# A change to a kernel

A Trainium2 kernel in raw Bass. Each change is traced through the code before it is run; then its result is given, and at the end why.

## The inputs

From the reference program:

~~~python
D_MODEL = 2048
BATCH = 1
SEQ = 256
DEPTH = 1
DEC_BATCH = 8
DEC_SEQ = 1
PAST_LEN = 2048
PAGE_SIZE = 128
D_MIX = D_MODEL
D_CONF = D_MIX // 2
D_LRU = D_MIX - D_CONF
N_CONF_GROUPS = 8
N_LRU_HEADS = 8
LRU_HEAD_DIM = D_LRU // N_LRU_HEADS
CONF_KERNEL = 31
LRU_CONV = 4
LRU_C = 8.0
N_GROUPS = 4
EXPERTS_PER_GROUP = 8
N_EXPERTS = N_GROUPS * EXPERTS_PER_GROUP
TOP_K = 2
D_EXPERT = D_MODEL // 4
D_PLE = 256
EPS = 1e-6
D_IN = 2 * D_CONF + 2 * D_LRU
kernel_name = "hybrid_conformer_rglru_hmoe_step"
~~~

The reference program's inputs, by name, type and shape:

~~~text
x_prompt: float32 [1, 256, 2048]
x_sample: float32 [8, 1, 2048]
state_conf_conv: float32 [1, 8, 30, 1024]
state_lru_conv: float32 [1, 8, 3, 1024]
state_lru_h: float32 [1, 8, 1024]
p_prompt: float32 [1, 1, 256, 256]
p_sample: float32 [1, 8, 1, 256]
norm1_g: float32 [1, 2048]
w_in: float32 [1, 2048, 4096]
b_in: float32 [1, 4096]
conf_dw_w: float32 [1, 31, 1024]
conf_dw_b: float32 [1, 1024]
conf_ln_g: float32 [1, 1024]
conf_ln_b: float32 [1, 1024]
lru_conv_w: float32 [1, 4, 1024]
lru_conv_b: float32 [1, 1024]
lru_wa: float32 [1, 8, 128, 128]
lru_ba: float32 [1, 8, 128]
lru_wx: float32 [1, 8, 128, 128]
lru_bx: float32 [1, 8, 128]
lru_lambda: float32 [1, 1024]
w_out: float32 [1, 2048, 2048]
norm2_g: float32 [1, 2048]
w_grp: float32 [1, 2048, 4]
b_grp: float32 [1, 4]
w_rt: float32 [1, 2048, 32]
b_rt: float32 [1, 32]
w_gate: float32 [1, 32, 2048, 512]
w_up: float32 [1, 32, 2048, 512]
w_down: float32 [1, 32, 512, 2048]
ple_norm_g: float32 [1, 2048]
w_ple: float32 [1, 256, 2048]
w_pg: float32 [1, 2048, 2048]
b_pg: float32 [1, 2048]
final_g: float32 [2048]
~~~

## The kernel

This version passes the check below. Parts that the changes do not touch are left out, as marked.

~~~python
import numpy as np
import concourse.bass as bass
from concourse import mybir
from concourse.alu_op_type import AluOpType as ALU
ACT = mybir.ActivationFunctionType
F32 = mybir.dt.float32
I32 = mybir.dt.int32
U32 = mybir.dt.uint32
AX = mybir.AxisListType.X
D = 2048
SEQ = 256
NB = 8
TOK = SEQ + NB
DC = 1024
CK = 31
LK = 4
E = 32
NG = 4
EG = E // NG
F = D // 4
DP = 256
EPS = 1e-6
P = 128
KD = D // P
TC = DC // P
ROWS = [P, P, NB]
# ... lines 27 to 33 left out
WIN = 64
NSLOT = 2 * TOK
XW = NSLOT + WIN
HALF = NSLOT // 2
# ... lines 38 to 40 left out
V_N1, V_PN, V_BIN, V_BPG, V_DWB, V_LNG, V_LNB = 248, 264, 280, 312, 328, 336, 344
V_LW, V_LB, V_BA, V_BX, V_LAM, V_H0 = 352, 384, 392, 400, 408, 416
NV = 480
GROUP_COL = [0, 256, 512, 768, 2048, 2560, 3072, 3584]
UW = CK - 1 + TOK
LW = LK - 1 + TOK
CT_IN, CT_OUT, CT_PLE, CT_PG = 0, 32, 48, 64
def build(nc, a, o):
    top = [((nc.sbuf_base + 31) // 32) * 32]
    def region(size):
        at = top[0]
        top[0] += size
        assert top[0] <= nc.sbuf_usable_end, (top[0], nc.sbuf_usable_end)
        return at
    def place(name, shape, dt, at):
        return nc.alloc_sbuf_tensor_at(name, shape, dt, offset=at)
    def sem(name):
        return nc.alloc_semaphore(name)
    r_ring = region(NS * 8192)
    r_h = region(3 * 8192)
# ... lines 61 to 67 stand in the diff
    at = r_big + TC * UW * 4
    mix = place("mix", [P, KD, TOK], F32, at)
    stage = place("stage", [P, 2, DC], F32, at)
    lstage = place("lstage", [P, DC], F32, at + 8192)
    vrow = place("vrow", [P, 4, P], F32, at + 12288)
    ptmp = place("ptmp", [P, 240], F32, at + 14336)
    at += KD * TOK * 4
    L = place("L", [P, TC, LW], F32, at)
# ... lines 76 to 78 left out
    br = place("br", [P, NG + E], F32, at)
    at += 160
# ... lines 81 to 91 stand in the diff
    R = place("R", [P, 4, TOK], F32, r_xs + 16640)
    I = place("I", [P, 2, TOK], F32, r_xs + 20864)
    sc_out = place("sc_out", [P, DC], F32, r_xs)
    sl_out = place("sl_out", [P, DC], F32, r_xs + 4096)
    sh_out = place("sh_out", [P, DC], F32, r_xs + 8192)
# ... lines 97 to 99 left out
    onehot = place("onehot", [P, 3, NSLOT], F32, r_xt)
# ... lines 101 to 107 left out
    at = r_const
    ident = place("ident", [P, P], F32, at)
    ones = place("ones", [P, P], F32, at + 512)
# ... lines 111 to 116 stand in the diff
    sg = place("sg", [P, TOK], F32, at + 9280)
    g2 = place("g2", [P, KD], F32, at + 10336)
    negc = place("negc", [P, TC], F32, at + 10400)
    ssum = place("ssum", [P, 4], F32, at + 10432)
    rstd = place("rstd", [P, 4], F32, at + 10464)
# ... lines 122 to 135 left out
    wts = rt("wts", [P, 2, 3])
    rowix = rt("rowix", [P, 2, 3], I32)
# ... lines 138 to 169 left out
    ps = nc.alloc_psum_tensor("ps", [P, 8, 512], F32)
    y_dram = nc.dram_tensor("y_sorted", (2 * XW, D), F32, kind="Internal").ap()
# ... lines 172 to 178 stand in the diff
    p_loaded = sem("p_loaded")
    fing_loaded = sem("fing_loaded")
    consts_ready = sem("consts_ready")
    iotas_ready = sem("iotas_ready")
    act_order = sem("act_order")
    dve_order = sem("dve_order")
# ... lines 185 to 191 stand in the diff
    xT_dve = sem("xT_dve")
    xT_act = sem("xT_act")
    state_turned = sem("state_turned")
    state_used = sem("state_used")
    acc_full = sem("acc_full")
# ... lines 197 to 222 left out
    h_added = sem("h_added")
    tail_turned = sem("tail_turned")
# ... lines 225 to 230 stand in the diff
    assigned = sem("assigned")
# ... lines 232 to 237 stand in the diff
    sort_act = sem("sort_act")
    pad_ready = sem("pad_ready")
# ... lines 240 to 242 left out
    expert_steps = ("window", "products", "silu", "gated", "turned", "hid", "down", "evac")
    main = {n: sem(f"main_{n}") for n in expert_steps}
    extra = {n: sem(f"extra_{n}") for n in expert_steps}
# ... lines 246 to 257 stand in the diff
    def chunk_view(n):
        if n < CH_IN:
# ... lines 260 to 310 left out
    def _(sp):
        def load(n):
            src, w = chunk_view(n)
            if n >= CH_PG0 and n - NS < CH_PG0:
                sp.wait_ge(*used_expert(E - 1, n - CH_PG0))
            elif n >= NS:
                sp.wait_ge(*used(n - NS))
            if w == 256:
                dst = ring[:, slot(n), :].rearrange("p (k h c) -> p k h c", c=w, h=2)
                for half in range(2):
                    sp.dma_start(dst[:, :, half, :], src[half]).then_inc(slot_loaded[slot(n)], 16)
# ... lines 322 to 329 stand in the diff
            s = slot(CH_FRONT + j)
            sp.wait_ge(*used(CH_FRONT + j - NS))
            sp.dma_start(ring[:, s:s + 1, :], expert_view(0, j)).then_inc(slot_loaded[s], 16)
        with sp.Fori(1, E) as e:
            for j in range(CH_EXP):
                sp.wait_ge(*used_expert(e - 1, j))
                s = slot(CH_FRONT + j)
                sp.dma_start(ring[:, s:s + 1, :], expert_view(e, j)).then_inc(slot_loaded[s], 16)
        sp.wait_ge(table_out, 16)
        n_over = sp.value_load(offs[0:1, 40:41], min_val=0, max_val=MAX_OVER)
        with sp.If(n_over > 0):
            sp.wait_ge(main["down"], E)
            with sp.Fori(0, n_over) as i:
                e = sp.value_load(ov_dram[bass.ds(i, 1), 0:1], min_val=0, max_val=E - 1)
# ... lines 344 to 351 stand in the diff
        pool.memset(ones[:, :], 1.0).then_inc(consts_ready, 1)
        pool.memset(U[:, :, 0:CK - 1], 0.0).then_inc(consts_ready, 1)
        pool.memset(L[:, :, 0:LK - 1], 0.0).then_inc(consts_ready, 1)
        pool.memset(zeros[:, :], 0.0).then_inc(zeros_ready, 1)
        pool.wait_ge(consts_ready, 4)
        pool.affine_select(out=ident[:, :], in_=ident[:, :], compare_op=ALU.not_equal, fill=1.0,
                           base=0, pattern=[[-1, P]], channel_multiplier=1).then_inc(consts_ready, 1)
        pool.dma_start(o["conf_sample"][0, :, 0:CK - 2, :], a["state_conf_conv"][0, :, 1:CK - 1, :])\
# ... lines 360 to 365 stand in the diff
                          .rearrange("(p r) (a b) -> p (r a) b", p=P, b=512),
                          zeros[:, :].unsqueeze(1).broadcast_to([P, FILL // P * 2, 512])).then_inc(y_out, 16)
        pool.wait_ge(tail_taken, 1)
        pool.dma_start(o["conf_prompt"][0, 0, :, :], sc_out[0:CK - 1, :]).then_inc(state_out, 16)
        pool.dma_start(o["conf_sample"][0, :, CK - 2, :], sc_out[CK - 1:CK - 1 + NB, :]).then_inc(state_out, 16)
        pool.wait_ge(tail_taken, 2)
        pool.dma_start(o["lru_prompt"][0, 0, :, :], sl_out[0:LK - 1, :]).then_inc(state_out, 16)
        pool.dma_start(o["lru_sample"][0, :, LK - 2, :], sl_out[LK - 1:LK - 1 + NB, :]).then_inc(state_out, 16)
        pool.wait_ge(tail_taken, 3)
        pool.dma_start(o["h_prompt"][0, :, :], sh_out[0:1, :]).then_inc(state_out, 16)
        pool.dma_start(o["h_sample"][0, :, :], sh_out[1:1 + NB, :]).then_inc(state_out, 16)
# ... lines 377 to 395 left out
        with pool.Fori(0, E, 2) as e2:
            for par in range(2):
                start = pool.value_load(offs[0:1, bass.ds(e2 + par, 1)], min_val=0, max_val=NSLOT)
                pool.wait_ge(main["evac"], 2 * (e2 + par) + 2)
# ... lines 400 to 404 left out
        with pool.If(n_over > 0):
            pool.sem_inc(over_free, 1)
            with pool.Fori(0, n_over) as i:
                start = pool.value_load(ov_dram[bass.ds(i, 1), 1:2], min_val=0, max_val=NSLOT)
                pool.wait_ge(extra["evac"], 2 * i + 2)
                pool.dma_start(rows_of(start + XW), ysb[:, 0, :]).then_inc(over_out, 16)
                pool.wait_ge(over_out, 16 * (i + 1))
                pool.sem_inc(over_free, 1)
# ... lines 413 to 427 stand in the diff
        def turn(out, src, r):
            if r == P:
                return pe.transpose(out, src, ident[:, :])
            return pe.matmul(out, src, ident[:, :], start=True, stop=True)
        def dense(n, chunk0, rhs, kt, wait_k=None):
# ... lines 433 to 436 left out
            for k in range(kt):
                if kt == KD:
                    ch, kk = chunk0 + k // 4, k % 4
                    w = ring[:, slot(ch), kk * 512 + (n % 4) * P:kk * 512 + (n % 4) * P + P]
                    first, done = n % 4 == 0 and kk == 0, n % 4 == 3 and kk == 3
                else:
                    ch = chunk0 + k
                    w = ring[:, slot(ch), (n - CT_PLE) * P:(n - CT_PLE + 1) * P]
                    first, done = n == CT_PLE, False
# ... lines 446 to 449 left out
                mm = pe.matmul(ps[:, n % 3, 0:TOK], w, rhs[:, k, :], start=(k == 0), stop=(k == kt - 1))
                if done and k < kt - 1:
                    mm.then_inc(chunk_used, 1)
            mm.then_inc(acc_full, 1)
        pe.wait_ge(consts_ready, 5)
        pe.wait_ge(rows_loaded, 16 * N_ROWS)
        widths = [P, 120, 104, P]
        c0 = 0
        for b in range(4):
            w = widths[b]
# ... lines 460 to 477 stand in the diff
                        pe.wait_ge(xT_dve, base + k // 2)
                    else:
# ... lines 480 to 488 stand in the diff
            pe.wait_ge(lconv_done, j + 1)
            if j >= 1:
# ... lines 491 to 493 left out
        def mean():
            pe.wait_ge(conv_done, TC)
            for j in range(TC):
                mm = pe.matmul(ps[:, 6, 0:TOK], ones[:, :], mix[:, j, :], start=(j == 0), stop=(j == TC - 1))
            mm.then_inc(mean_full, 1)
        def var(p):
            pe.wait_ge(sq_ready, 2 * p + 2)
            for j in range(2 * p, 2 * p + 2):
                mm = pe.matmul(ps[:, 7, 0:TOK], ones[:, :], sq[:, j % 2, :], start=(j == 0), stop=(j == TC - 1))
            mm.then_inc(sq_used, 1)
        def wait_xT(k):
            if k % 2 == 0:
                pe.wait_ge(xT_dve, k // 2 + 1)
            else:
# ... lines 508 to 513 stand in the diff
                mean()
# ... lines 515 to 521 left out
        def turn_back(m, base_free):
            pe.wait_ge(hT_ready, m + 1)
            if m >= 2:
                pe.wait_ge(h_added, m - 1)
            for c in range(3):
                r = ROWS[c]
                last = turn(ps[0:r, 3 + m % 2, c * P:(c + 1) * P], hT_tile(m)[:, c * P:c * P + r], r)
            last.then_inc(h_turned, 1)
        def hT_tile(m):
            return hT[:, m % 2, :]
        def turn_tails(which):
            if which:
                pe.wait_ge(tail_taken, which)
            for j in range(TC):
                src, r = [(U[:, j, SEQ:UW], CK - 1 + NB), (L[:, j, SEQ:LW], LK - 1 + NB), (htail[:, j, :], 1 + NB)][which]
                last = turn(ps[0:r, 5 + j // 4, (j % 4) * P:(j % 4 + 1) * P], src, r)
            last.then_inc(tail_turned, 1)
        for n in range(CT_OUT, CT_PLE):
            dense(n, CH_IN + 4 * ((n - CT_OUT) // 4), mix, KD, wait_mix if n == CT_OUT else None)
            if n > CT_OUT:
                turn_back(n - CT_OUT - 1, 0)
# ... lines 543 to 549 stand in the diff
            for k in range(KD):
# ... lines 551 to 555 left out
                mm = pe.matmul(ps[0:r, 5, c * 64:c * 64 + NG + E], xT[:, k, c * P:c * P + r], wr[:, k, :],
                               start=(k == 0), stop=(k == KD - 1))
        mm.then_inc(logits_full, 1)
# ... lines 559 to 566 left out
        for c in range(3):
            mm = pe.matmul(ps[:, 6, 192:192 + E], ones[0:ROWS[c], :], asg[0:ROWS[c], c, :],
                           start=(c == 0), stop=(c == 2))
        mm.then_inc(ranks_full, 1)
        pe.wait_ge(p_loaded, 32)
        for k in range(2):
            for c in range(3):
                r = ROWS[c]
                last = pe.transpose(ps[:, 7 - 4 * k, c * P:c * P + r], prow[0:r, c, k * P:(k + 1) * P], ident[0:r, 0:r])
        last.then_inc(p_turned, 1)
        pe.wait_ge(onehot_ready, 3)
        m = 0
        for half in range(2):
            for k in range(KD):
                if m >= 2:
# ... lines 582 to 588 stand in the diff
        pe.wait_ge(pT_ready, 2)
# ... lines 590 to 592 left out
        def expert(i, sems, slots, loaded, release_chunks):
            pe.wait_ge(sems["window"], i + 1)
            for j in range(4):
                loaded(2 * j)
                loaded(2 * j + 1)
                for kk in range(4):
                    k = 4 * j + kk
                    for part in range(2):
                        mm = pe.matmul(ps[part * WIN:(part + 1) * WIN, 0, :], xwin[:, k, :],
                                       ring[:, slots[2 * j + part], kk * F:(kk + 1) * F],
                                       start=(k == 0), stop=(k == KD - 1))
                if j < 3 and release_chunks:
                    mm.then_inc(chunk_used, 1)
# ... lines 606 to 612 left out
            for t in range(4):
                loaded(8 + t)
                for b in range(2):
                    for half in range(2):
                        q = 2 * half + b
                        mm = pe.matmul(ps[half * WIN:(half + 1) * WIN, 2 + b, :], hid[:, t, :],
                                       ring[:, slots[8 + t], q * 512:(q + 1) * 512], start=(t == 0), stop=(t == 3))
                if t < 3 and release_chunks:
                    mm.then_inc(chunk_used, 1)
            mm.then_inc(sems["down"], 1)
# ... lines 623 to 629 left out
        with pe.If(n_over > 0):
            with pe.Fori(0, n_over) as i:
                def over_wait(j):
# ... lines 633 to 639 stand in the diff
            else:
                pe.wait_ge(xT_act, 16 + k // 2 + 1)
        def turn_prod(m):
            pe.wait_ge(prod_ready, m + 1)
            if m >= 2:
                pe.wait_ge(h_added, KD + m - 1)
            for c in range(3):
                r = ROWS[c]
                last = turn(ps[0:r, 3 + m % 2, c * P:(c + 1) * P], pleT[:, m, c * P:c * P + r], r)
            last.then_inc(h_turned, 1)
# ... lines 650 to 655 left out
    def _(act):
        order = [0]
        def step(ins):
            order[0] += 1
            ins.then_inc(act_order, 1)
# ... lines 661 to 668 stand in the diff
        act.wait_ge(vec_ready, 1)
        lam = vT[:, V_LAM:V_LAM + TC]
        link(act.activation(spt[:, 0, :], lam, ACT.Abs))
        link(act.activation(spt[:, 0, :], spt[:, 0, :], ACT.Exp, scale=-1.0))
        step(act.activation(spt[:, 1, :], spt[:, 0, :], ACT.Ln, bias=ones[:, 0:1]))
        def take_xT(base, gain):
            for k in range(1, KD, 2):
                act.wait_ge(x_turned, 2 * base + k + 1)
                act.activation(xT[:, k, :], ps[:, 4, 0:TOK], ACT.Copy, scale=gain(k)).then_inc(xT_act, 1)
# ... lines 678 to 681 left out
        act.dma_start(wr[:, :, 0:NG], a["w_grp"][0].rearrange("(p k) n -> p k n", k=KD)).then_inc(router_loaded, 16)
# ... lines 683 to 688 stand in the diff
                act.wait_ge(scan_done, 1)
            act.activation(R[:, j % 4, :], ps[:, 3, 0:TOK], ACT.Sigmoid, bias=vT[:, V_BA + j:V_BA + j + 1])
# ... lines 691 to 694 left out
        def decays(b):
            act.wait_ge(gates_taken, 4 * b + 4)
            act.wait_ge(vec_ready, 2)
# ... lines 698 to 703 left out
            for j in range(4):
                last = act.activation(R[:, j, :], R[:, j, :], ACT.Exp, scale=negc[:, 4 * b + j:4 * b + j + 1])
# ... lines 706 to 708 left out
        for n in range(CT_OUT):
# ... lines 710 to 734 left out
            if 25 <= n < 29:
                p = n - 25
                for j in range(2 * p, 2 * p + 2):
# ... lines 738 to 740 left out
                    act.activation(sq[:, j % 2, :], mix[:, j, :], ACT.Square).then_inc(sq_ready, 1)
# ... lines 742 to 744 left out
        for j in range(TC):
            act.wait_ge(scaled, j + 1)
            act.activation(mix[:, j, :], mix[:, j, :], ACT.Silu, scale=vT[:, V_LNG + j:V_LNG + j + 1],
                           bias=vT[:, V_LNB + j:V_LNB + j + 1]).then_inc(mixc_ready, 1)
        for m in range(KD):
            n = CT_OUT + m
            act.wait_ge(acc_full, n + 1)
# ... lines 752 to 757 stand in the diff
        act.wait_ge(softmax_in, 1)
        act.activation(gex[:, :, :], gex[:, :, :], ACT.Exp)
# ... lines 760 to 765 stand in the diff
            act.wait_ge(sort_full, m + 1)
            act.activation(xsort[:, k, half * HALF:(half + 1) * HALF], ps[:, 5, 0:HALF], ACT.Copy,
                           scale=g2[:, k:k + 1]).then_inc(sort_act, 1)
        for m in range(KD):
            n = CT_PLE + m
            act.wait_ge(acc_full, n + 1)
            act.activation(pleT[:, m, :], ps[:, n % 3, 0:TOK], ACT.Copy).then_inc(acc_free, 1)
        def expert(i, par, sems):
# ... lines 774 to 776 left out
            if sems is main:
                act.wait_ge(y_out, (i + 1) * 16)
            act.activation(ysb[:, par, 0:512], ps[:, 2, :], ACT.Copy).then_inc(sems["evac"], 1)
        act.wait_ge(table_ready, 1)
        with act.Fori(0, E, 2) as e2:
            for par in range(2):
                expert(e2 + par, par, main)
        act.wait_ge(table_out, 16)
        n_over = act.value_load(offs[0:1, 40:41], min_val=0, max_val=MAX_OVER)
        with act.If(n_over > 0):
# ... lines 787 to 795 stand in the diff
            act.wait_ge(acc_full, n + 1)
            if m >= 2:
# ... lines 798 to 810 stand in the diff
        def step(ins):
            order[0] += 1
            ins.then_inc(dve_order, 1)
            return order[0]
        def link(ins):
# ... lines 816 to 859 stand in the diff
                dve.tensor_scalar(xT[:, k, :], ps[:, 3, 0:TOK], gain(k), None, ALU.mult).then_inc(xT_dve, 1)
        take_xT(0, lambda k: vT[:, V_N1 + k:V_N1 + k + 1])
# ... lines 862 to 867 left out
        link(dve.reciprocal(t, t))
        link(dve.tensor_tensor(ln1, ln1, t, ALU.mult))
        link(dve.tensor_tensor(ln1, ln1, z, ALU.mult))
# ... lines 871 to 876 stand in the diff
                n = 4 * (j // 2) + 2 + j % 2
                dve.wait_ge(acc_free, n + 1)
                dve.tensor_tensor(U[:, j, CK - 1:], U[:, j, CK - 1:], gate_buf[j % 2][:, :], ALU.mult)\
                    .then_inc(u_ready, 1)
            dve.wait_ge(u_ready, p + 2)
            last = {}
            for t in range(CK):
                for j in (p, p + 1):
# ... lines 885 to 888 left out
                    else:
                        dve.wait_ge(dve_order, last[j])
# ... lines 891 to 961 left out
        def add_back(m, base):
            dve.wait_ge(h_turned, base + m + 1)
            b = ps[:, 3 + m % 2, :]
            cols = slice(m * P, (m + 1) * P)
            dve.tensor_tensor(h[:, 0:2, cols], h[:, 0:2, cols], b[:, 0:2 * P].rearrange("p (c d) -> p c d", c=2), ALU.add)
            dve.tensor_tensor(h[0:NB, 2, cols], h[0:NB, 2, cols], b[0:NB, 2 * P:3 * P], ALU.add).then_inc(h_added, 1)
        for m in range(KD):
            add_back(m, 0)
            if m in (2, 4, 6):
                w = m // 2 - 1
                dst, r = [(sc_out, CK - 1 + NB), (sl_out, LK - 1 + NB), (sh_out, 1 + NB)][w]
# ... lines 973 to 984 stand in the diff
        link(dve.memset(rank[:, :, :], 0.0))
        dve.wait_ge(logits_full, 1)
        lg = ps[:, 5, 0:192].rearrange("p (c n) -> p c n", c=3)
        dve.tensor_tensor(logit[:, 0:2, :], lg[:, 0:2, 0:NG + E], br[:, :].unsqueeze(1).broadcast_to([P, 2, NG + E]), ALU.add)
        link(dve.tensor_tensor(logit[0:NB, 2, :], lg[0:NB, 2, 0:NG + E], br[0:NB, :], ALU.add))
        link(dve.tensor_copy(gl[:, :, 0:NG], logit[:, :, 0:NG]))
        for c in range(3):
            last = dve.max(gmx[:, c, :], gl[:, c, :])
        link(last)
        for c in range(3):
            last = dve.max_index(gix[:, c, :], gmx[:, c, :], gl[:, c, :])
# ... lines 996 to 1036 left out
        for q in range(2):
# ... lines 1038 to 1040 left out
            link(dve.tensor_reduce(pos[:, q, :], prod[:, :, :], AX, ALU.add))
        link(dve.tensor_tensor(pos[:, :, :], pos[:, :, :], rnk[:, :, :], ALU.add))
        dve.wait_ge(iotas_ready, 6)
        for c in range(3):
# ... lines 1045 to 1051 stand in the diff
        link(dve.memset(offs[0:1, E:E + 1], NSLOT))
        cb = cnt[:, :].unsqueeze(2).broadcast_to([P, E, 4])
        wb = win64[:, :].unsqueeze(1).broadcast_to([P, E, 4])
# ... lines 1055 to 1088 left out
        def take_results(i, par, sems):
            dve.wait_ge(sems["down"], i + 1)
            if sems is main:
# ... lines 1092 to 1102 left out
        with dve.If(n_over > 0):
            with dve.Fori(0, n_over) as i:
                start = dve.value_load(ov_dram[bass.ds(i, 1), 1:2], min_val=0, max_val=NSLOT)
                dve.wait_ge(main["down"], E)
# ... lines 1107 to 1141 stand in the diff
    cw = a["conf_dw_w"].rearrange("l t (c p) -> (l t c) p", p=P)
    yield vrow[:, 0, :], cw[0:P, :]
    yield vrow[0:120, 1, :], cw[P:248, :]
    at = 0
    for name, n in (("norm1_g", 16), ("ple_norm_g", 16), ("b_in", 32), ("b_pg", 16), ("conf_dw_b", 8),
                    ("conf_ln_g", 8), ("conf_ln_b", 8)):
        yield vrow[at:at + n, 2, :], rows(a[name])
        at += n
    yield vrow[0:32, 3, :], a["lru_conv_w"].rearrange("l t (c p) -> (l t c) p", p=P)
    yield vrow[32:40, 3, :], rows(a["lru_conv_b"])
    yield vrow[40:48, 3, :], a["lru_ba"].rearrange("l h j -> (l h) j")
# ... lines 1153 to 1161 stand in the diff
          "w_gate", "w_up", "w_down", "ple_norm_g", "w_ple", "w_pg", "b_pg", "final_g"]
OUTPUTS = [("y_prompt", (1, SEQ, D)), ("y_sample", (NB, 1, D)), ("conf_prompt", (1, 1, CK - 1, DC)),
           ("conf_sample", (1, NB, CK - 1, DC)), ("lru_prompt", (1, 1, LK - 1, DC)),
           ("lru_sample", (1, NB, LK - 1, DC)), ("h_prompt", (1, 1, DC)), ("h_sample", (1, NB, DC))]
# ... lines 1166 to 1181 left out
~~~

## The check

Each version is built for the chip and then run in the instruction-level simulator with its race detector on. The run must end, and the outputs must be finite and agree with the reference within bounds. A version can fail by a data race, a semaphore race, a deadlock, NaN or inf, wrong values, a read of memory that it has not written, or a refusal by the build. The simulator fills memory that was never written with NaN and refuses most reads of bytes that still belong to an earlier tile. The race detector takes semaphore waits and drains, with what follows from them, as order. Queue order serves between TensorE's matmuls and transposes, except in the row-tile case below; on another engine it does not order a compute instruction's write after an earlier compute instruction's read, whatever the distance. It also counts as data races, when nothing orders them, two engines on one PSUM bank and 32-partition quadrant, reads included; two matmuls from different row tiles of one tiling mode into one bank and quadrant; and two Pool instructions in which different Q7 cores both read or both write the same 16 partitions, the cores being counted from each operand's start partition. A wait on an engine's compute instruction covers its earlier compute instructions. Most reads of SBUF or PSUM bytes last written under another tensor's name are refused, padding included.

## Change 1, to the kernel above

~~~diff
--- before.py
+++ after.py
@@ -61,7 +61,7 @@
     r_big = region(KD * XW * 4)
     r_xs = region(3 * 8192)
     r_xt = region(KD * TOK * 4)
-    r_const = region(10616 // 32 * 32)
+    r_const = region(10592)
     ring = place("ring", [P, NS, D], F32, r_ring)
     h = place("h", [P, 3, D], F32, r_h)
     U = place("U", [P, TC, UW], F32, r_big)
@@ -81,11 +81,15 @@
     htail = place("htail", [P, TC, NB + 1], F32, at)
     at += 288
     assert at <= r_big + KD * XW * 4
+    sdump2 = place("sdump2", [P, 512], F32, r_big + 4 * 8192)
     xsort = place("xsort", [P, KD, XW], F32, r_big)
     g0 = place("g0", [P, 3, D], F32, r_big)
+    hg = place("hg", [P, 3, D], F32, r_big)
     fing = place("fing", [P, D], F32, r_big + 3 * 8192)
-    xs = place("xs", [P, 3, D], F32, r_xs)
-    xs2 = place("xs2", [P, 3, KD, P], F32, r_xs)
+    xdump = place("xdump", [P, 2, D], F32, r_xs)
+    sdump = place("sdump", [P, 512], F32, r_xs + 12288)
+    dg = place("dg", [P, 3, P], F32, r_xs + 16896)
+    g1 = place("g1", [P, 3, D], F32, r_xs + 16896)
     lxc = place("lxc", [P, TC, TOK], F32, r_xs)
     wa = place("wa", [P, TC, P], F32, r_xs + 8448)
     wx = place("wx", [P, TC, P], F32, r_xs + 8448 + 4096)
@@ -111,6 +115,7 @@
     vT = place("vT", [P, NV], F32, at + 1024)
     T = place("T", [P, 4, TOK], F32, at + 2944)
     pconv = place("pconv", [P, TC, NB], F32, at + 2944)
+    sqp = place("sqp", [P, 3, 4], F32, r_const + 10496)
     zeros = place("zeros", [P, 512], F32, at + 3200)
     sq = place("sq", [P, 2, TOK], F32, at + 7168)
     plru = place("plru", [P, TC, NB], F32, at + 7168)
@@ -172,7 +177,8 @@
     ov_dram = nc.dram_tensor("over_table", (MAX_OVER, 2), I32, kind="Internal").ap()
     slot_loaded = [sem(f"slot_loaded{i}") for i in range(NS)]
     chunk_used = sem("chunk_used")
-    x_loaded = sem("x_loaded")
+    x_loaded = [sem(f"x_loaded{c}") for c in range(3)]
+    late_rows = sem("late_rows")
     rows_loaded = sem("rows_loaded")
     gates_loaded = sem("gates_loaded")
     router_loaded = sem("router_loaded")
@@ -185,7 +191,7 @@
     zeros_ready = sem("zeros_ready")
     ms_ready = sem("ms_ready")
     root_ready = sem("root_ready")
-    xs_ready = sem("xs_ready")
+    dg_ready = sem("dg_ready")
     vec_turned = sem("vec_turned")
     vec_ready = sem("vec_ready")
     x_turned = sem("x_turned")
@@ -225,6 +231,7 @@
     tail_taken = sem("tail_taken")
     state_out = sem("state_out")
     ssq_act = sem("ssq_act")
+    ssum_set = sem("ssum_set")
     logits_full = sem("logits_full")
     softmax_in = sem("softmax_in")
     softmax_out = sem("softmax_out")
@@ -232,6 +239,7 @@
     ranks_full = sem("ranks_full")
     table_ready = sem("table_ready")
     table_out = sem("table_out")
+    hot_ready = sem("hot_ready")
     onehot_ready = sem("onehot_ready")
     sort_full = sem("sort_full")
     sort_dve = sem("sort_dve")
@@ -246,12 +254,14 @@
     over_loaded = sem("over_loaded")
     over_out = sem("over_out")
     over_free = sem("over_free")
-    rows_back = sem("rows_back")
-    rows_back2 = sem("rows_back2")
-    h2_first = sem("h2_first")
+    rows_back = [sem(f"rows_back{c}") for c in range(3)]
+    h2_ready = sem("h2_ready")
+    h2_small = sem("h2_small")
+    pool_order = sem("pool_order")
     pg_ready = sem("pg_ready")
     prod_ready = sem("prod_ready")
     y_ready = sem("y_ready")
+    y_act = sem("y_act")
     out_done = sem("out_done")
     block = nc.Block()
     block.__enter__()
@@ -322,8 +332,10 @@
             else:
                 dst = ring[:, slot(n), :].rearrange("p (k c) -> p k c", c=w)
                 sp.dma_start(dst, src).then_inc(slot_loaded[slot(n)], 16)
-        sp.dma_start(h[:, 0:2, :], a["x_prompt"][0].rearrange("(c p) d -> p c d", p=P)).then_inc(x_loaded, 16)
-        sp.dma_start(h[0:NB, 2, :], a["x_sample"][:, 0, :]).then_inc(x_loaded, 16)
+        sp.dma_start(h[:, 1, :], a["x_prompt"][0, P:2 * P, :]).then_inc(x_loaded[1], 16)
+        sp.dma_start(h[0:NB, 2, :], a["x_sample"][:, 0, :]).then_inc(x_loaded[2], 16)
+        sp.dma_start(h[:, 0, :], a["x_prompt"][0, 0:P, :]).then_inc(x_loaded[0], 16)
+        sp.wait_ge(rows_loaded, 16 * N_ROWS)
         for n in range(CH_FRONT):
             load(n)
         for j in range(CH_EXP):
@@ -344,8 +356,15 @@
                 sp.wait_ge(over_free, i + 1)
                 for j in range(CH_EXP):
                     sp.dma_start(ring[:, j:j + 1, :], expert_view(e, j)).then_inc(over_loaded, 16)
+        for c in range(3):
+            sp.wait_ge(rows_back[c], 32)
         for n in range(CH_PG0, CH_PG0 + CH_OUT):
             load(n)
+        for c in (2, 0):
+            sp.wait_ge(y_ready, 1 if c == 2 else 2)
+            dst = o["y_prompt"][0, c * P:(c + 1) * P, :] if c < 2 else o["y_sample"][:, 0, :]
+            sp.dma_start(dst, hg[0:ROWS[c], c, :]).then_inc(out_done, 16)
+        sp.wait_ge(out_done, 48)
     @block.gpsimd
     def _(pool):
         pool.memset(ident[:, :], 0.0).then_inc(consts_ready, 1)
@@ -360,6 +379,7 @@
             .then_inc(state_out, 16)
         pool.dma_start(o["lru_sample"][0, :, 0:LK - 2, :], a["state_lru_conv"][0, :, 1:LK - 1, :])\
             .then_inc(state_out, 16)
+        pool.wait_ge(acc_full, 8)
         pool.wait_ge(zeros_ready, 1)
         for x in range(2):
             pool.dma_start(y_dram[2 * XW - FILL + x * FILL // 2:2 * XW - FILL + (x + 1) * FILL // 2, :]
@@ -413,15 +433,17 @@
         pool.wait_ge(main["window"], E + 1)
         for c in range(3):
             r = ROWS[c]
-            pool.indirect_dma_start(g0[0:r, c, :], None, y_dram[:, :],
-                                    bass.IndirectOffsetOnAxis(ap=rowix[0:r, 0, c:c + 1], axis=0))\
-                .then_inc(rows_back, 16)
-        pool.wait_ge(h2_first, 3)
-        for c in range(3):
-            r = ROWS[c]
-            pool.indirect_dma_start(g0[0:r, c, :], None, y_dram[:, :],
-                                    bass.IndirectOffsetOnAxis(ap=rowix[0:r, 1, c:c + 1], axis=0))\
-                .then_inc(rows_back2, 16)
+            for q, g in ((0, g0), (1, g1)):
+                pool.indirect_dma_start(g[0:r, c, :], None, y_dram[:, :],
+                                        bass.IndirectOffsetOnAxis(ap=rowix[0:r, q, c:c + 1], axis=0))\
+                    .then_inc(rows_back[c], 16)
+        pool.wait_ge(rows_back[2], 32)
+        for q, g in ((0, g0), (1, g1)):
+            pool.tensor_scalar(g[0:NB, 2, :], g[0:NB, 2, :], wts[0:NB, q, 2:3], None, ALU.mult).then_inc(pool_order, 1)
+        pool.wait_ge(pool_order, 2)
+        pool.tensor_tensor(h[0:NB, 2, :], h[0:NB, 2, :], g0[0:NB, 2, :], ALU.add).then_inc(pool_order, 1)
+        pool.wait_ge(pool_order, 3)
+        pool.tensor_tensor(h[0:NB, 2, :], h[0:NB, 2, :], g1[0:NB, 2, :], ALU.add).then_inc(h2_small, 1)
         pool.wait_ge(state_out, 16 * 8)
     @block.tensor
     def _(pe):
@@ -460,18 +482,23 @@
             last = pe.transpose(ps[:, 7, c0:c0 + w], vrow[0:w, b, :], ident[0:w, 0:w])
             c0 += w
         last.then_inc(vec_turned, 1)
-        for j in range(TC):
-            if j >= 2:
-                pe.wait_ge(state_used, j - 1)
-            pe.transpose(ps[:, 5 + j % 2, 0:120], stage[0:120, 0, j * P:(j + 1) * P], ident[0:120, 0:120])
-            pe.transpose(ps[:, 5 + j % 2, 120:240], stage[0:120, 1, j * P:(j + 1) * P], ident[0:120, 0:120])\
-                .then_inc(state_turned, 1)
-        pe.wait_ge(vec_ready, 1)
-        for j in range(TC):
-            last = pe.transpose(ps[:, 7, j * 24:(j + 1) * 24], lstage[0:24, j * P:(j + 1) * P], ident[0:24, 0:24])
-        last.then_inc(state_turned, 1)
+        def turn_states(first):
+            if first == 0:
+                pe.wait_ge(late_rows, 32)
+            for j in range(first, first + 4):
+                if j >= 4:
+                    pe.wait_ge(state_used, j - 3)
+                b = 3 + j % 4
+                pe.transpose(ps[:, b, 0:120], stage[0:120, 0, j * P:(j + 1) * P], ident[0:120, 0:120])
+                pe.transpose(ps[:, b, 120:240], stage[0:120, 1, j * P:(j + 1) * P], ident[0:120, 0:120])\
+                    .then_inc(state_turned, 1)
+        def turn_lru_states():
+            pe.wait_ge(vec_ready, 1)
+            for j in range(TC):
+                last = pe.transpose(ps[:, 7, j * 24:(j + 1) * 24], lstage[0:24, j * P:(j + 1) * P], ident[0:24, 0:24])
+            last.then_inc(state_turned, 1)
         def turn_x(base, src, ready):
-            pe.wait_ge(xs_ready, ready)
+            pe.wait_ge(dg_ready, ready)
             for k in range(KD):
                 if k >= 2:
                     if k % 2 == 0:
@@ -480,9 +507,9 @@
                         pe.wait_ge(xT_act, base + k // 2)
                 for c in range(3):
                     r = ROWS[c]
-                    last = pe.transpose(ps[:, 3 + k % 2, c * P:c * P + r], src(c, k), ident[0:r, 0:r])
+                    last = pe.matmul(ps[:, 3 + k % 2, c * P:c * P + r], src(c, k), dg[0:r, c, 0:r], start=True, stop=True)
                 last.then_inc(x_turned, 1)
-        turn_x(0, lambda c, k: xs[0:ROWS[c], c, k * P:(k + 1) * P], 3)
+        turn_x(0, lambda c, k: h[0:ROWS[c], c, k * P:(k + 1) * P], 3)
         def lru_gates(j):
             if j == 0:
                 pe.wait_ge(gates_loaded, 32)
@@ -508,6 +535,10 @@
                 pe.wait_ge(xT_act, k // 2 + 1)
         for n in range(CT_OUT):
             dense(n, 4 * (n // 4), xT, KD, wait_xT if n == 0 else None)
+            if n < 2:
+                turn_states(4 * n)
+            if n == 1:
+                turn_lru_states()
             if 20 <= n < 28:
                 lru_gates(n - 20)
             if n == 23:
@@ -543,7 +574,7 @@
             if n - CT_OUT in (2, 4, 6):
                 turn_tails((n - CT_OUT) // 2 - 1)
         turn_back(KD - 1, 0)
-        turn_x(8, lambda c, k: xs2[0:ROWS[c], c, k, :], 6)
+        turn_x(8, lambda c, k: h[0:ROWS[c], c, k:D:KD], 6)
         pe.wait_ge(router_loaded, 16 * 4)
         for c in range(3):
             r = ROWS[c]
@@ -582,7 +613,7 @@
                     pe.wait_ge(sort_dve if m % 2 == 0 else sort_act, m // 2)
                 for c in range(3):
                     r = ROWS[c]
-                    mm = pe.matmul(ps[:, 4 + m % 2, 0:HALF], xs2[0:r, c, k, :],
+                    mm = pe.matmul(ps[:, 4 + m % 2, 0:HALF], h[0:r, c, k:D:KD],
                                    onehot[0:r, c, half * HALF:(half + 1) * HALF], start=(c == 0), stop=(c == 2))
                 mm.then_inc(sort_full, 1)
                 m += 1
@@ -633,7 +664,7 @@
                     if j == 0:
                         pe.wait_ge(over_loaded, 16 * CH_EXP * (i + 1))
                 expert(i, extra, list(range(CH_EXP)), over_wait, False)
-        turn_x(16, lambda c, k: g0[0:ROWS[c], c, k * P:(k + 1) * P], 9)
+        turn_x(16, lambda c, k: h[0:ROWS[c], c, k * P:(k + 1) * P], 9)
         def wait_xT3(k):
             if k % 2 == 0:
                 pe.wait_ge(xT_dve, 16 + k // 2 + 1)
@@ -661,8 +692,19 @@
         def link(ins):
             step(ins)
             act.wait_ge(act_order, order[0])
-        for dst, src in row_loads(a, vrow, stage, lstage, g2):
-            act.dma_start(dst, src).then_inc(rows_loaded, 16)
+        for n, (dst, src) in enumerate(row_loads(a, vrow, stage, lstage, g2)):
+            act.dma_start(dst, src).then_inc(rows_loaded if n < N_ROWS else late_rows, 16)
+        sums = [0]
+        def squares(dst, src, out):
+            if sums[0]:
+                act.wait_ge(ssq_act, sums[0])
+            sums[0] += 1
+            act.activation(dst, src, ACT.Square, accum_out=out).then_inc(ssq_act, 1)
+        act.wait_ge(ssum_set, 1)
+        for c in (1, 2):
+            r = ROWS[c]
+            act.wait_ge(x_loaded[c], 16)
+            squares(xdump[0:r, 1, :], h[0:r, c, :], ssum[0:r, c:c + 1])
         act.wait_ge(ms_ready, 1)
         act.activation(ssum[:, 0:3], ssum[:, 0:3], ACT.Sqrt).then_inc(root_ready, 1)
         act.wait_ge(consts_ready, 5)
@@ -683,6 +725,11 @@
         act.dma_start(wr[:, :, NG:], a["w_rt"][0].rearrange("(p k) n -> p k n", k=KD)).then_inc(router_loaded, 16)
         act.dma_start(br[:, 0:NG], a["b_grp"][0].partition_broadcast(P)).then_inc(router_loaded, 16)
         act.dma_start(br[:, NG:], a["b_rt"][0].partition_broadcast(P)).then_inc(router_loaded, 16)
+        def quarter_squares(q, base, dump):
+            act.wait_ge(h_added, base + 4 * q + 4)
+            for c in range(3):
+                r = ROWS[c]
+                squares(dump[0:r, :], h[0:r, c, 512 * q:512 * (q + 1)], sqp[0:r, c, q:q + 1])
         def gates(j):
             act.wait_ge(gates_full, j + 1)
             if j >= 4:
@@ -752,6 +799,9 @@
             if m >= 2:
                 act.wait_ge(h_turned, m - 1)
             act.activation(hT[:, m % 2, :], ps[:, n % 3, 0:TOK], ACT.Copy).then_inc(hT_ready, 1)
+            if m % 4 == 1 and m > 4:
+                quarter_squares(m // 4 - 1, 0, sdump)
+        quarter_squares(3, 0, sdump)
         act.wait_ge(ms_ready, 2)
         act.activation(ssum[:, 0:3], ssum[:, 0:3], ACT.Sqrt).then_inc(root_ready, 1)
         take_xT(8, lambda k: g2[:, k:k + 1])
@@ -760,6 +810,10 @@
         act.activation(ex[:, :], ex[:, :], ACT.Exp).then_inc(softmax_out, 1)
         act.wait_ge(p_turned, 1)
         act.activation(pT[:, 1, :], ps[:, 3, 0:TOK], ACT.Copy).then_inc(pT_ready, 1)
+        for c in range(3):
+            r = ROWS[c]
+            act.wait_ge(hot_ready, c + 1)
+            act.activation(onehot[0:r, c, :], onehot[0:r, c, :], ACT.Copy, scale=rstd[0:r, c:c + 1]).then_inc(onehot_ready, 1)
         act.wait_ge(pad_ready, 1)
         for m in range(1, 2 * KD, 2):
             half, k = m // KD, m % KD
@@ -787,9 +841,16 @@
             with act.Fori(0, n_over) as i:
                 act.wait_ge(over_free, i + 1)
                 expert(i, 0, extra)
+        act.dma_start(fing[:, :], a["final_g"].partition_broadcast(P)).then_inc(fing_loaded, 16)
+        for c in (0, 2, 1):
+            r = ROWS[c]
+            if c == 2:
+                act.wait_ge(h2_small, 1)
+            else:
+                act.wait_ge(h2_ready, 1 + c)
+            squares(g0[0:r, c, :], h[0:r, c, :], ssum[0:r, c:c + 1])
         act.wait_ge(ms_ready, 3)
         act.activation(ssum[:, 0:3], ssum[:, 0:3], ACT.Sqrt).then_inc(root_ready, 1)
-        act.dma_start(fing[:, :], a["final_g"].partition_broadcast(P)).then_inc(fing_loaded, 16)
         take_xT(16, lambda k: vT[:, V_PN + k:V_PN + k + 1])
         for m in range(KD):
             n = CT_PG + m
@@ -798,13 +859,15 @@
                 act.wait_ge(prod_ready, m - 1)
             act.activation(gate_tail(m), ps[:, n % 3, 0:TOK], ACT.Sigmoid,
                            bias=vT[:, V_BPG + m:V_BPG + m + 1]).then_inc(acc_free, 1)
+            if m % 4 == 2 and m > 4:
+                quarter_squares(m // 4 - 1, KD, sdump2)
+        quarter_squares(3, KD, sdump2)
         act.wait_ge(ms_ready, 4)
         act.activation(ssum[:, 0:3], ssum[:, 0:3], ACT.Sqrt).then_inc(root_ready, 1)
-        for c in range(3):
-            act.wait_ge(y_ready, c + 1)
-            dst = o["y_prompt"][0, c * P:(c + 1) * P, :] if c < 2 else o["y_sample"][:, 0, :]
-            act.dma_start(dst, h[0:ROWS[c], c, :]).then_inc(out_done, 16)
-        act.wait_ge(out_done, 48)
+        act.wait_ge(dg_ready, 10)
+        act.activation(hg[:, 1, :], hg[:, 1, :], ACT.Copy, scale=rstd[:, 1:2]).then_inc(y_act, 1)
+        act.wait_ge(y_act, 1)
+        act.dma_start(o["y_prompt"][0, P:2 * P, :], hg[:, 1, :]).then_inc(out_done, 16)
     @block.vector
     def _(dve):
         order = [0]
@@ -816,44 +879,26 @@
             dve.wait_ge(dve_order, step(ins))
         def stt(out, in0, s, in1, op0, op1):
             return dve.scalar_tensor_tensor(out=out, in0=in0, scalar=s, in1=in1, op0=op0, op1=op1)
-        def mean_square(dump, n):
+        def inverse_rms(n):
+            dve.tensor_scalar(ssum[:, 0:3], ssum[:, 0:3], 1.0 / D, EPS, ALU.mult, ALU.add).then_inc(ms_ready, 1)
+            dve.wait_ge(root_ready, n)
+            return dve.reciprocal(rstd[:, 0:3], ssum[:, 0:3])
+        def diagonals():
             for c in range(3):
                 r = ROWS[c]
-                last = dve.tensor_tensor_reduce(dump[0:r, c, :], h[0:r, c, :], h[0:r, c, :], 1.0, 0.0, ALU.mult,
-                                                ALU.add, ssum[0:r, c:c + 1])
-            link(last)
-            dve.tensor_scalar(ssum[:, 0:3], ssum[:, 0:3], 1.0 / D, EPS, ALU.mult, ALU.add).then_inc(ms_ready, 1)
-            dve.wait_ge(root_ready, n)
-            link(dve.reciprocal(rstd[:, 0:3], ssum[:, 0:3]))
-        link(dve.memset(ssum[:, :], 1.0))
-        dve.wait_ge(x_loaded, 32)
-        mean_square(xs, 1)
-        for c in range(3):
-            r = ROWS[c]
-            dve.tensor_scalar(xs[0:r, c, :], h[0:r, c, :], rstd[0:r, c:c + 1], None, ALU.mult).then_inc(xs_ready, 1)
+                dve.tensor_scalar(dg[0:r, c, 0:r], ident[0:r, 0:r], rstd[0:r, c:c + 1], None, ALU.mult)\
+                    .then_inc(dg_ready, 1)
+        dve.memset(ssum[:, :], 1.0).then_inc(ssum_set, 1)
+        dve.wait_ge(ssum_set, 1)
+        dve.wait_ge(x_loaded[0], 16)
+        link(dve.tensor_tensor_reduce(xdump[:, 0, :], h[:, 0, :], h[:, 0, :], 1.0, 0.0, ALU.mult, ALU.add, ssum[:, 0:1]))
+        dve.wait_ge(ssq_act, 2)
+        link(inverse_rms(1))
+        dve.wait_ge(consts_ready, 5)
+        diagonals()
         dve.wait_ge(vec_turned, 1)
         dve.tensor_copy(vT[:, :], ps[:, 7, 0:NV]).then_inc(vec_ready, 1)
         dve.wait_ge(vec_ready, 1)
-        cw = vT[:, 0:TC * (CK - 1)].rearrange("p (t c) -> p c t", c=TC)
-        for j in range(TC):
-            dve.wait_ge(state_turned, j + 1)
-            link(dve.tensor_tensor(ptmp[:, :].rearrange("p (b t) -> p b t", b=NB),
-                                   ps[:, 5 + j % 2, 0:240].rearrange("p (b t) -> p b t", b=NB),
-                                   cw[:, j:j + 1, :].broadcast_to([P, NB, CK - 1]), ALU.mult))
-            dve.tensor_reduce(pconv[:, j, :], ptmp[:, :].rearrange("p (b t) -> p b t", b=NB), AX, ALU.add)\
-                .then_inc(state_used, 1)
-            dve.wait_ge(state_used, j + 1)
-        link(dve.tensor_tensor(pconv[:, :, :], pconv[:, :, :],
-                               vT[:, V_DWB:V_DWB + TC].unsqueeze(2).broadcast_to([P, TC, NB]), ALU.add))
-        dve.wait_ge(state_turned, TC + 1)
-        lw = vT[:, V_LW:V_LW + TC * (LK - 1)].rearrange("p (t c) -> p c t", c=TC)
-        for j in range(TC):
-            link(dve.tensor_tensor(ptmp[:, 0:24].rearrange("p (b t) -> p b t", b=NB),
-                                   ps[:, 7, j * 24:(j + 1) * 24].rearrange("p (b t) -> p b t", b=NB),
-                                   lw[:, j:j + 1, :].broadcast_to([P, NB, LK - 1]), ALU.mult))
-            link(dve.tensor_reduce(plru[:, j, :], ptmp[:, 0:24].rearrange("p (b t) -> p b t", b=NB), AX, ALU.add))
-        link(dve.tensor_tensor(plru[:, :, :], plru[:, :, :],
-                               vT[:, V_LB:V_LB + TC].unsqueeze(2).broadcast_to([P, TC, NB]), ALU.add))
         def take_xT(base, gain):
             for k in range(0, KD, 2):
                 dve.wait_ge(x_turned, 2 * base + k + 1)
@@ -871,6 +916,28 @@
         link(dve.tensor_scalar(t, vT[:, V_LAM:V_LAM + TC], -1.0, 0.0, ALU.mult, ALU.max))
         link(dve.tensor_tensor(t, t, ln1, ALU.add))
         dve.tensor_scalar(negc[:, :], t, -8.0, None, ALU.mult).then_inc(vec_ready, 1)
+        dve.wait_ge(vec_ready, 2)
+        link(dve.memset(sqp[:, :, :], 0.0))
+        cw = vT[:, 0:TC * (CK - 1)].rearrange("p (t c) -> p c t", c=TC)
+        for j in range(TC):
+            dve.wait_ge(state_turned, j + 1)
+            link(dve.tensor_tensor(ptmp[:, :].rearrange("p (b t) -> p b t", b=NB),
+                                   ps[:, 3 + j % 4, 0:240].rearrange("p (b t) -> p b t", b=NB),
+                                   cw[:, j:j + 1, :].broadcast_to([P, NB, CK - 1]), ALU.mult))
+            dve.tensor_reduce(pconv[:, j, :], ptmp[:, :].rearrange("p (b t) -> p b t", b=NB), AX, ALU.add)\
+                .then_inc(state_used, 1)
+            dve.wait_ge(state_used, j + 1)
+        link(dve.tensor_tensor(pconv[:, :, :], pconv[:, :, :],
+                               vT[:, V_DWB:V_DWB + TC].unsqueeze(2).broadcast_to([P, TC, NB]), ALU.add))
+        dve.wait_ge(state_turned, TC + 1)
+        lw = vT[:, V_LW:V_LW + TC * (LK - 1)].rearrange("p (t c) -> p c t", c=TC)
+        for j in range(TC):
+            link(dve.tensor_tensor(ptmp[:, 0:24].rearrange("p (b t) -> p b t", b=NB),
+                                   ps[:, 7, j * 24:(j + 1) * 24].rearrange("p (b t) -> p b t", b=NB),
+                                   lw[:, j:j + 1, :].broadcast_to([P, NB, LK - 1]), ALU.mult))
+            link(dve.tensor_reduce(plru[:, j, :], ptmp[:, 0:24].rearrange("p (b t) -> p b t", b=NB), AX, ALU.add))
+        link(dve.tensor_tensor(plru[:, :, :], plru[:, :, :],
+                               vT[:, V_LB:V_LB + TC].unsqueeze(2).broadcast_to([P, TC, NB]), ALU.add))
         dve.wait_ge(consts_ready, 5)
         for p in range(0, TC, 2):
             for j in (p, p + 1):
@@ -973,12 +1040,10 @@
                 dve.wait_ge(tail_turned, w + 1)
                 dve.tensor_copy(dst[0:r, :].rearrange("p (a b) -> p a b", a=2), ps[0:r, 5:7, :]).then_inc(tail_taken, 1)
         dve.wait_ge(h_added, KD)
-        dve.wait_ge(state_out, 16 * 8)
-        mean_square(xs, 2)
-        for c in range(3):
-            r = ROWS[c]
-            dve.tensor_scalar(xs2[0:r, c, :, :], h[0:r, c, :].rearrange("t (p k) -> t k p", k=KD),
-                              rstd[0:r, c:c + 1], None, ALU.mult).then_inc(xs_ready, 1)
+        dve.wait_ge(ssq_act, 2 + 12)
+        link(dve.tensor_reduce(ssum[:, 0:3], sqp[:, :, :], AX, ALU.add))
+        link(inverse_rms(2))
+        diagonals()
         take_xT(8, lambda k: g2[:, k:k + 1])
         link(dve.memset(logit[:, :, :], 0.0))
         link(dve.memset(gl[:, :, :], -3.0e38))
@@ -1045,7 +1110,7 @@
             r = ROWS[c]
             link(dve.tensor_scalar(onehot[0:r, c, :], iota[0:r, :], pos[0:r, 0, c:c + 1], None, ALU.is_equal))
             stt(onehot[0:r, c, :], iota[0:r, :], pos[0:r, 1, c:c + 1], onehot[0:r, c, :], ALU.is_equal, ALU.add)\
-                .then_inc(onehot_ready, 1)
+                .then_inc(hot_ready, 1)
         link(dve.tensor_scalar(rnk[:, :, :], rnk[:, :, :], float(WIN), float(XW), ALU.is_ge, ALU.mult))
         link(dve.tensor_tensor(rowix[:, :, :], pos[:, :, :], rnk[:, :, :], ALU.add))
         link(dve.tensor_copy(offs[0:1, 0:E], off[0:1, :]))
@@ -1107,35 +1172,39 @@
                 take_window(start, extra["window"])
                 expert(i, extra)
                 take_results(i, 0, extra)
-        for q, s in ((0, rows_back), (1, rows_back2)):
-            dve.wait_ge(s, 48)
-            for c in range(3):
-                r = ROWS[c]
-                ins = stt(h[0:r, c, :], g0[0:r, c, :], wts[0:r, q, c:c + 1], h[0:r, c, :], ALU.mult, ALU.add)
-                if q == 0:
-                    ins.then_inc(h2_first, 1)
-            if q == 0:
-                dve.wait_ge(h2_first, 3)
-        link(ins)
-        mean_square(g0, 3)
-        for c in range(3):
-            r = ROWS[c]
-            dve.tensor_scalar(g0[0:r, c, :], h[0:r, c, :], rstd[0:r, c:c + 1], None, ALU.mult).then_inc(xs_ready, 1)
+        for c in range(2):
+            dve.wait_ge(rows_back[c], 32)
+            link(stt(h[:, c, :], g0[:, c, :], wts[:, 0, c:c + 1], h[:, c, :], ALU.mult, ALU.add))
+            stt(h[:, c, :], g1[:, c, :], wts[:, 1, c:c + 1], h[:, c, :], ALU.mult, ALU.add).then_inc(h2_ready, 1)
+        dve.wait_ge(ssq_act, 2 + 12 + 3)
+        link(inverse_rms(3))
+        diagonals()
         take_xT(16, lambda k: vT[:, V_PN + k:V_PN + k + 1])
+        dve.wait_ge(fing_loaded, 16)
+        def final_gain(q):
+            cols = slice(512 * q, 512 * (q + 1))
+            dve.wait_ge(h_added, KD + 4 * q + 4)
+            dve.tensor_tensor(hg[:, 0:2, cols], h[:, 0:2, cols], fing[:, cols].unsqueeze(1).broadcast_to([P, 2, 512]),
+                              ALU.mult)
+            link(dve.tensor_tensor(hg[0:NB, 2, cols], h[0:NB, 2, cols], fing[0:NB, cols], ALU.mult))
         for m in range(KD):
             dve.wait_ge(acc_free, freed(CT_PG + m))
             dve.tensor_tensor(pleT[:, m, :], pleT[:, m, :], gate_tail(m), ALU.mult).then_inc(prod_ready, 1)
             if m:
                 add_back(m - 1, KD)
+            if m and m % 4 == 0:
+                final_gain(m // 4 - 1)
         add_back(KD - 1, KD)
-        dve.wait_ge(h_added, 2 * KD)
-        mean_square(g0, 4)
-        dve.wait_ge(fing_loaded, 16)
-        for c in range(3):
+        final_gain(3)
+        dve.wait_ge(ssq_act, 2 + 12 + 3 + 12)
+        link(dve.tensor_reduce(ssum[:, 0:3], sqp[:, :, :], AX, ALU.add))
+        inverse_rms(4).then_inc(dg_ready, 1)
+        dve.wait_ge(dg_ready, 10)
+        for c in (2, 0):
             r = ROWS[c]
-            stt(h[0:r, c, :], h[0:r, c, :], rstd[0:r, c:c + 1], fing[0:r, :], ALU.mult, ALU.mult).then_inc(y_ready, 1)
+            dve.tensor_scalar(hg[0:r, c, :], hg[0:r, c, :], rstd[0:r, c:c + 1], None, ALU.mult).then_inc(y_ready, 1)
     block.__exit__(None, None, None)
-N_ROWS = 18
+N_ROWS = 16
 def row_loads(a, vrow, stage, lstage, g2):
     def rows(x):
         return x.rearrange("l (r p) -> (l r) p", p=P)
@@ -1153,9 +1222,9 @@
     yield vrow[48:56, 3, :], a["lru_bx"].rearrange("l h j -> (l h) j")
     yield vrow[56:64, 3, :], rows(a["lru_lambda"])
     yield vrow[64:128, 3, :], a["state_lru_h"].rearrange("l b (c p) -> (l b c) p", p=P)
+    yield g2[:, :], a["norm2_g"].rearrange("l (p k) -> p (l k)", k=KD)
     yield stage[0:120, :, :], a["state_conf_conv"].rearrange("l (q b) t c -> (b t) (l q) c", q=2)
     yield lstage[0:24, :], a["state_lru_conv"].rearrange("l b t c -> (l b t) c")
-    yield g2[:, :], a["norm2_g"].rearrange("l (p k) -> p (l k)", k=KD)
 INPUTS = ["x_prompt", "x_sample", "state_conf_conv", "state_lru_conv", "state_lru_h", "p_prompt", "p_sample",
           "norm1_g", "w_in", "b_in", "conf_dw_w", "conf_dw_b", "conf_ln_g", "conf_ln_b", "lru_conv_w", "lru_conv_b",
           "lru_wa", "lru_ba", "lru_wx", "lru_bx", "lru_lambda", "w_out", "norm2_g", "w_grp", "b_grp", "w_rt", "b_rt",
~~~

### Trace

1. Hunks in order.
- Layout: `r_const` 10616//32*32 = 10592, unchanged. New `sdump2`, `hg`, `xdump`, `sdump`, `dg`, `g1`, `sqp`; `xs` and `xs2` go.
- Semaphores: `x_loaded` and `rows_back` per row block, `late_rows`, `dg_ready`, `ssum_set`, `hot_ready`, `h2_ready`, `h2_small`, `pool_order`, `y_act`.
- SP: x in three loads, a wait on `rows_loaded`, a wait on `rows_back`, two output stores.
- Pool: fill DMAs after `acc_full` 8; both gathers at once; row block 2 combined on Pool.
- PE: states turned in banks 3..6 after dense 0 and 1; `turn_x` as a matmul by `dg`; the sort reads `h`.
- ACT: squares, quarter squares, scaling of `onehot`, `fing` load moved up, output block 1.
- DVE: `inverse_rms`, `diagonals`, states later, the `state_out` wait removed, new tail.
- Rows: `N_ROWS` 16, `g2` moved before the two state loads.

2. Bytes. `sqp` is 10496..10544 of `r_const`, after `rstd` (10464..10480). In `r_xs` (24576): `xdump` 0..16384, `sdump` 12288..14336, `dg` 16896..18432. `g1` runs 16896..41472, and 24576 + 16896 = 41472, so it ends exactly with `r_xt`. `sdump2` is 32768..34816 of `r_big` (37888), past `fing`. All inside their regions.

3. Row counts. 2 + 7 + (conv_w, conv_b, ba, bx, lambda, h) 6 + g2 = 16, then `stage` and `lstage` on `late_rows`, waited at 32. Matches.

4. First norm. ACT adds two to `ssq_act` for c = 1, 2; DVE does c = 0 and waits for 2. `xdump` halves are separate, and the second ACT square waits for the first. `dg_ready` reaches 3, then 6, 9, and 10 at the end, as `turn_x` and the final wait expect. src.T @ diag(rstd) is the scaled transpose, in fp32 into PSUM. Closed.

5. Are states in banks 3..6 safe? Dense 0 waits for all eight `xT_dve` and `xT_act`, so banks 3 and 4 have been read. For j = 4, `state_used` 1 is needed, for j = 7, 4; DVE supplies these from dense 0's turns. No cycle. Bank 7 waits for `vec_ready` 1. `gate_buf`'s place is left out, so its overlap with `plru` or `pconv` cannot be checked.

6. Quarter squares. m = 5, 9, 13 and one more give 12, so `ssq_act` is 14; three more give 17; m = 6, 10, 14 and one more give 29. The waits say 14, 17, 29. At m = 5 ACT needs `h_added` 4, from `turn_back(3)` after dense m = 4; `hT_ready` is already 6. At m = 9 it needs 8, from dense m = 8. No deadlock. `sqp` is zeroed once, which serves partitions 8..127 of column 2. `sdump` covers parts of `wa` and `wx`, whose last PE read precedes `acc_full`. Closed.

7. `dg` overlaps `R` and the first row of `g1`. The `R` writes follow `gates_full`, after the PE reads of `dg`. The third `dg` write follows `ssq_act` 17, which rests on `h2_ready` 2 and `h2_small`, so all `g1` reads are finished. Closed.

8. The removed `dve.wait_ge(state_out, 16 * 8)`. What did it protect? Pool's six tail DMAs read `sc_out` (0..4096), `sl_out` (4096..8192) and `sh_out` (8192..12288) of `r_xs`. Formerly DVE waited before writing `xs` over them. Now `xs` is gone and `dg` begins at 16896, so DVE's immediate write is clear. Who writes 0..12288 next?

9. `pleT` is 16 × 264 × 4 = 16896 bytes per partition, and ACT writes it before the experts. Its `place` line is left out, but the regions narrow it. `r_big` holds `xsort`, `h` and the ring are live, and `r_const` is too small. `r_xt` receives `xT` again in the tail while `pleT` is still read as the multiplicand for `prod_ready`. What remains is `r_xs`, and `g1` begins exactly at `r_xs + 16896`, the end of a `pleT` placed at `r_xs`. So `pleT` tiles m = 0..11 lie on the bytes those DMAs read.

10. Does anything order them? ACT writes `pleT[:, m, :]` after `act.wait_ge(acc_full, n + 1)`. That chain runs through PE, `pT_ready`, the sort, DVE and the router; formerly it contained DVE's wait on 128. Now the only printed wait on `state_out` is Pool's at its end. Pool issuing later work does not by itself show the DMAs complete: the Trainium skill's DMA page says the ordering available is the completion semaphore. `tail_taken` orders the DMA after the DVE write, not the ACT write after the DMA's read. Pool's lines 377 to 395 are left out and could hold such a wait, but the closing wait for the same 128 would then be redundant.

11. The moved `fing` load. ACT issues it after its last expert, with no wait. It writes 24576..32768 of `r_big`, inside `xsort` (k = 10..13). DVE takes a window numbered E, since Pool waits for `main["window"]` E + 1. ACT's last evacuation rests on `main["down"]` E, and no printed line ties that to window E. Formerly `ms_ready` 3 preceded the load. The DVE loop is left out, so this second race is likely, not certain; with overflow experts, their windows would order it.

12. The rest. `onehot` scaled on ACT: `hot_ready` c + 1, then `onehot_ready` 3 for PE. The sort's `h[..., k:D:KD]` is the index p·16 + k of the old `xs2`, and `g2` is applied at evacuation. Pool's g0, g1 and h chain waits 32, then `pool_order` 2 and 3; its operands are SBUF on partitions 0..7. `hg` is written after `ssq_act` 17, when the dumps in `g0` are finished. Output counts: `y_ready` 1 for c = 2, 2 for c = 0, and `out_done` 48 from three stores. Closed.

13. Weighing. Counts, banks, operands and formulas close. Two lost orders remain: ACT's `pleT` writes against the tail DMAs' reads, which is met first, and `fing` against the last window's read of `xsort`. Each depends on a placement or loop left out, though the bytes point strongly to the first. The forecast is a data race reported by the detector.

Verdict before the run: it fails with a data race (chance of passing: 27 in 100).

### Result

The version failed with a data race.

~~~text
RaceCondition: Single-core race (core 0)
WRITE(fing_65) without proper synchronization with prior op READ(xsort_62) which is DVE instruction #694, but this WRITE is only synchronized with DVE instructions through #693. The current op is SDMA packets on HWDGE queue of Activation (qActDynamicHW) engines 0,1,2,3,4,5,6,7,8,9,10,11,12,13,14,15 (#24 on engine 0).
Prior Instruction I-4450 : DVE TensorCopy out=[dt.float32@xwin_85_set:[[1024, 128], [1, 1024]]] in=[dt.float32@xsort_62_set:R[DVE_tmp_4453][[9472, 128], [592, 16], [1, 64]]]  update:S[main_window]++1
Current Instruction I-3201 : ACT DMACopy out=[dt.float32@fing_65_set:[[2048, 128], [1, 2048]]] in=[dt.float32@in_final_g_dram_set:[[0, 128], [1, 2048]]] queue=qActDynamicHW mode=Copy oob_is_err=True cce_op=AluOpType.bypass single_packet=False ant_dge_precooked=True  update:S[fing_loaded]+=16
~~~

## Trying a fix

Step 11 found this. DVE #694 is the `TensorCopy` from `xsort_62` to `xwin_85` that increments `main_window`; ACT's `fing_65` load is ordered only through #693. The load needs the wait for window E that Pool already has, placed directly before it.

~~~diff
--- before.py
+++ after.py
@@ -842,4 +842,5 @@
                 act.wait_ge(over_free, i + 1)
                 expert(i, 0, extra)
+        act.wait_ge(main["window"], E + 1)
         act.dma_start(fing[:, :], a["final_g"].partition_broadcast(P)).then_inc(fing_loaded, 16)
         for c in (0, 2, 1):
~~~

Count E + 1 of `main["window"]` completes the last main read of `xsort` before ACT issues the load; overflow reads are ordered through their experts. DVE reaches window E without needing `fing`, so no cycle is expected, and Pool already relies on the same count. No bytes or increments are added. The run got past the `pleT` writes of step 9 unreported; a later fault among the tail's reused bytes remains the risk. Chance of passing: 80 in 100.

The patched version passed the check.

The patched version passes, which confirms the missing order; the patched version was not run on a chip. The patch cures the fault with the order it needs. It gives up any overlap of the `fing` load with the copy of window E. The load could instead go behind the `squares` loop, where `h2_ready` rests on Pool's same wait. The pass does not show what orders step 9's `pleT`, which rests on left-out lines.

## Why change 1 failed

A write by one engine's DMA needs an order after another engine's last read of the same bytes; that rule is the checker's. Before the change, `act.wait_ge(ms_ready, 3)` stood in front of the load, and DVE raised that count only after all its window copies. On a chip the overlap is possible, but the bytes belong to the window past the last expert, whose use, if any, would stand in left-out lines, so harm to outputs is unclear.

The trace in hindsight. The outcome was right, but the trace ranked another cause first. Step 11 named the reported pair and the missing order, while calling it "likely, not certain".

Step 13 is false in "met first": the reported race is `fing` against `xsort`. Its "Two lost orders remain" is one too many for the checker, since one added wait makes the version pass. Steps 9 and 10 placed `pleT` by inference from left-out lines. The patched version still has no `state_out` wait on DVE and passes, so the checker reports no such race. Which left-out line orders or separates the two is not shown.

Step 11's "k = 10..13" recounts correctly: a k takes 592 × 4 = 2368 bytes, 24576 / 2368 is 10.4 and 32768 / 2368 is 13.8. The pass also settles step 5's open overlap for the simulator.

To carry over. When a DMA load is moved ahead of a wait, find every tensor sharing its destination bytes and check that the last reader, including an extra prefetch trip past the loop's end, is covered by a wait still in front of it.
